# A change to a kernel

A Trainium2 kernel in Tile. Each change is traced through the code before it is run; then its result is given, and at the end why.

## The inputs

From the reference program:

~~~python
D_MODEL = 1024
BATCH = 1
SEQ = 256
DEPTH = 2
RET_HEADS = 4
RET_DK = 64
RET_DV = 128
RET_CHUNK = 128
ROPE_BASE = 10000.0
POOL_GROUPS = 4
POOL_DIM = 128
POOL_WINDOWS = (2, 4, 8, 16)
GDN_HEADS = 4
GDN_DK = 128
GDN_DV = 128
GDN_CONV = 4
GDN_CHUNK = 64
BRANCH_W = 512
N_BRANCH = 3
MOE_GROUPS = 4
MOE_EXPERTS_PER_GROUP = 4
MOE_TOP_K = 2
MOE_HIDDEN = 512
N_EXPERTS = MOE_GROUPS * MOE_EXPERTS_PER_GROUP
DEEPNORM_ALPHA = (2 * DEPTH) ** 0.25
DEEPNORM_BETA = (8 * DEPTH) ** -0.25
LN_EPS = 1e-5
RMS_EPS = 1e-6
IN_SIZES = (RET_HEADS * RET_DK, RET_HEADS * RET_DK, RET_HEADS * RET_DV, RET_HEADS * RET_DV,
            POOL_GROUPS * POOL_DIM,
            GDN_HEADS * GDN_DK, GDN_HEADS * GDN_DK, GDN_HEADS * GDN_DV, GDN_HEADS * GDN_DV,
            GDN_HEADS, GDN_HEADS,
            N_BRANCH * D_MODEL)
IN_COLS = sum(IN_SIZES)
kernel_name = "hybrid_retention_pool_gdn_hiermoe_deepnorm"
~~~

The reference program's inputs, by name, type and shape:

~~~text
x: float32 [1, 256, 1024]
w_in: float32 [2, 1024, 7176]
pool_w: float32 [2, 4, 128, 128]
pool_scale: float32 [2, 512]
conv_w: float32 [2, 4, 1536]
A_log: float32 [2, 4]
dt_bias: float32 [2, 4]
gdn_norm_w: float32 [2, 128]
w_branch: float32 [2, 3, 512, 1024]
w_out: float32 [2, 1024, 1024]
ln1_g: float32 [2, 1024]
ln1_b: float32 [2, 1024]
router_coarse_w: float32 [2, 1024, 4]
router_coarse_b: float32 [2, 4]
router_fine_w: float32 [2, 1024, 16]
router_fine_b: float32 [2, 16]
w_gate: float32 [2, 16, 1024, 512]
w_up: float32 [2, 16, 1024, 512]
w_down: float32 [2, 16, 512, 1024]
ln2_g: float32 [2, 1024]
ln2_b: float32 [2, 1024]
~~~

## The kernel

This version passes the check below. Parts that the changes do not touch are left out, as marked.

~~~python
import math
from contextlib import ExitStack
import numpy as np
import concourse.bass as bass
import concourse.tile as tile
from concourse import mybir
from concourse._compat import with_exitstack
F32 = mybir.dt.float32
F32R = mybir.dt.float32r
I32 = mybir.dt.int32
BF16 = mybir.dt.bfloat16
AF = mybir.ActivationFunctionType
ALU = mybir.AluOpType
AX = mybir.AxisListType
ET = mybir.EngineType
PSUM = bass.MemoryType.PSUM
P = 128
T = 256
D = 1024
DEPTH = 2
ALPHA = (2 * DEPTH) ** 0.25
LN_EPS = 1e-5
RMS_EPS = 1e-6
WINDOWS = (2, 4, 8, 16)
SLOTS = 32
NE = 16
BIG = 1e30
WIDE = P + SLOTS
COL = {"rqk": 0, "rv": 512, "rg": 1024, "pu": 1536, "gq": 2048, "gk": 2560, "gv": 3072, "gz": 3584,
       "ba": 4096, "gate": 4104}
GROUPS = (0, 2, 1, 3)
CONST = {}
CONST_W = 0
# ... lines 34 to 37 left out
FIRST_W = CONST["iota"][0]
# ... lines 39 to 48 left out
    def put(name, a):
        o, w = CONST[name]
        c[:, o:o + w] = np.asarray(a, np.float64).reshape(P, w)
# ... lines 52 to 86 left out
def trunk(ctx: ExitStack, tc: tile.TileContext, x, w_in, pool_w, pool_scale, conv_w, A_log, dt_bias, gdn_norm_w,
# ... lines 88 to 91 left out
    cpool = ctx.enter_context(tc.tile_pool(name="cpool", bufs=1))
    pool = ctx.enter_context(tc.tile_pool(name="pool", bufs=1))
    pa = ctx.enter_context(tc.tile_pool(name="pa", bufs=4, space=PSUM))
    pt = ctx.enter_context(tc.tile_pool(name="pt", bufs=3, space=PSUM))
    pg_ = ctx.enter_context(tc.tile_pool(name="pg", bufs=1, space=PSUM))
    uid = [0]
    def mk(shape, tag, dt=F32, bufs=1, pool_=None):
        uid[0] += 1
        return (pool_ or pool).tile(shape, dt, tag=tag, name=f"{tag}_{uid[0]}", bufs=bufs)
    def ps_a():
        return mk([P, 512], "a", bufs=4, pool_=pa)
    turn = [0]
    def ps_t():
        turn[0] += 1
        if turn[0] % 4 == 0:
            return mk([P, 512], "g", bufs=1, pool_=pg_)
        return mk([P, 512], "t", bufs=3, pool_=pt)
    def ps4():
        return ps_t().rearrange("p (h i) -> p h i", h=4)
    def ps2():
        return ps_t().rearrange("p (h i) -> p h i", h=2)
    def page(tag, dt=F32, bufs=1, n=1024):
        return mk([P, n], tag, dt, bufs)
    def h4(t):
        return t.rearrange("p (h i) -> p h i", h=4)
    def bh4(t):
        return t.rearrange("p (b h i) -> p b h i", b=2, h=4)
    def dump(name, ap):
        if name in dbg:
            nc.gpsimd.dma_start(dbg[name], ap)
    def small(tag, shape, dt=F32, bufs=1):
        return mk(shape, "s_" + tag, dt, bufs)
    xt = cpool.tile([P, 2, D], F32, name="xt")
    cst = cpool.tile([P, DENSE_0], F32, name="cst")
    R = [mk([P, 2048], f"R{i}") for i in range(5)]
# ... lines 127 to 137 left out
    def nxt(slots):
        slots.append(slots.pop(0))
        return slots[-1]
    def slots(dt):
        return [mk([P, 2048], n, dt) for n in ("X1", "X2", "W0", "W1")]
    def C(name):
        o, w = CONST[name]
        if o < DENSE_0:
            return cst[:, o:o + w]
        if o < DENSE_1:
            return Mb[8][:, o - DENSE_0:o - DENSE_0 + w]
        return Mb[9][:, o - DENSE_1:o - DENSE_1 + w]
    ident, lt, maskd, tri, ones = C("ident"), C("lt"), C("maskd"), C("tri"), C("ones")
# ... lines 151 to 158 left out
    chan = cpool.tile([P, 104], F32, name="chan")
    trib = cpool.tile([P, P], BF16, name="trib")
    onesb = cpool.tile([P, P], BF16, name="onesb")
    def load_prep():
        nc.sync.dma_start(cst[:, FIRST_W:], consts[:, FIRST_W:DENSE_0])
        prep = page("zs", bufs=2, n=512)
        nc.sync.dma_start(prep[0:96, 0:P], conv_w.rearrange("l i (c p) -> (l i c) p", p=P))
        nc.sync.dma_start(prep[96:104, 0:P], pool_scale.rearrange("l (g p) -> (l g) p", p=P))
        pch = ps_t()
        nc.vector.memset(onesb, 1.0)
        nc.tensor.transpose(pch[:, 0:104], prep[0:104, 0:P], ident[0:104, 0:104])
        nc.vector.tensor_copy(chan, pch[:, 0:104])
    ring = R[1:] + R[:1]
    def pieces(src, cond=None, slot=None):
        r = slot
        if r is None:
            r = ring.pop(0)
            ring.append(r)
        views, parts, at = [], [], 0
        for piece in r if type(r) is tuple else (r,):
            k = piece.shape[1] * src.shape[1] // 2048
            views.append(piece.rearrange("p (a b) -> p a b", a=k))
            parts.append(src[:, at:at + k, :])
            at += k
        def issue():
            for v, part in zip(views, parts):
                nc.sync.dma_start(v, part, **({} if cond is None else {"cond": cond}))
        return views, issue
    def unit(src):
        views, issue = pieces(src)
        issue()
        return views[0]
    def kp(ap2):
        return ap2.rearrange("(k p) c -> p k c", p=P)
    last_pow, last_eps = [None], [None]
    def rstd_of(src_var, n, eps, tag, tag_v=None):
        ve = small(tag_v or tag + "v", [P, n])
        last_eps[0] = nc.vector.tensor_scalar_add(ve, src_var, eps)
        r = small(tag, [P, n])
        last_pow[0] = nc.gpsimd.tensor_tensor(r, ve, C("mhalf")[:, 0:n], op=ALU.pow)
        return r
    def moments(b, halves):
        st = small("lnst", [P, 2, 6], bufs=2)
        mv = small("lnmv", [P, 2], bufs=2)
        for c in range(2):
            nc.vector.bn_stats(st[:, c, :], halves[c])
        nc.vector.bn_aggr(mv, st)
        return mv, rstd_of(mv[:, 1:2], 1, LN_EPS, *(("w1", "e2") if b else ("lnr", "lnrv")))
    def normalize(b, halves, mv, r, g_bc, b_bc, on_dve=(0, 1)):
# ... lines 208 to 217 left out
        for s, src in parts:
            nc.vector.scalar_tensor_tensor(xt[:, b, s], src, mv[:, 0:1], g_bc[:, s], op0=ALU.subtract, op1=ALU.mult)
        for s, src in parts:
            nc.vector.scalar_tensor_tensor(xt[:, b, s], xt[:, b, s], r, b_bc[:, s], op0=ALU.mult, op1=ALU.add)
    def bcast(t, src, n):
        nc.gpsimd.dma_start(t[:, 0:n], src.to_broadcast([P, n]))
        return t[:, 0:n]
    def transpose_rows(src, b, evac, after=None):
        s = src.rearrange("p (k c) -> p k c", k=8)
        for q in range(2):
            p = ps4()
            with tc.issue_after(after.ins) if after else ExitStack():
                for j in range(4):
                    done = nc.tensor.transpose(p[:, j, :], s[:, 4 * q + j, :], ident)
            after = done
            evac(p, slice(4 * q, 4 * q + 4), slice(b * P, (b + 1) * P))
        return done
    def split_evac(hi, lo):
        def f(p, ks, ts_):
            nc.scalar.copy(hi[:, ks, ts_], p)
            nc.vector.tensor_sub(lo[:, ks, ts_], p, hi[:, ks, ts_])
        return f
    def split_w(src, n=None):
        wh = nxt(whs)
        wl = nxt(wls)
        h, lo = (wh, wl) if n is None else (w.rearrange("p (k n) -> p k n", n=n) for w in (wh, wl))
        nc.scalar.copy(h, src)
        nc.vector.tensor_sub(lo, src, h)
        return wh, wl
    def mm3(acc, hi, lo, wh, wl, first, last):
        nc.tensor.matmul(acc, hi, wh, start=first, stop=False)
        nc.tensor.matmul(acc, lo, wh, start=False, stop=False)
        nc.tensor.matmul(acc, hi, wl, start=False, stop=last)
    def mh(t):
        return t[:, None, :].to_broadcast([P, 4, P])
    def flat(v):
        return v.rearrange("p a b -> p (a b)")
    tbs = [slice(0, P), slice(P, T)]
    for l in range(DEPTH):
# ... lines 257 to 260 left out
        done = None
        for b in range(2):
            done = transpose_rows(xt[:, b, :], b, split_evac(xh, xl), done)
        def proj(c0):
            acc = [ps_a(), ps_a()]
            for hf in range(2):
                u = lead.pop() if lead else unit(kp(w_in[l])[:, 4 * hf:4 * hf + 4, c0:c0 + 512])
                for q in range(2):
                    wh, wl = split_w(flat(u[:, 2 * q:2 * q + 2, :]))
                    for kk in range(2):
                        k = 4 * hf + 2 * q + kk
                        s = slice(kk * 512, kk * 512 + 512)
                        for b in range(2):
                            mm3(acc[b], xh[:, k, tbs[b]], xl[:, k, tbs[b]], wh[:, s], wl[:, s], k == 0, k == 7)
            return acc
        def gdn_conv(which, ci, cv):
            acc = proj(COL[which])
            tok = nxt(toks).rearrange("p (b c) -> p b c", b=2)
# ... lines 279 to 293 left out
                    def w(i):
                        c = l * 48 + i * 12 + ci * 4 + h
                        return chan[:, c:c + 1]
# ... lines 297 to 302 left out
        K = gdn_conv("gk", 1, h4(Mb[0][:, 0:1024]))
        Q = gdn_conv("gq", 0, h4(Mb[0][:, 1024:2048]))
        V = gdn_conv("gv", 2, h4(Mb[5][:, 0:1024]))
        def sm(tag, shape=None):
            return small(tag, shape or [P, 2, 4])
        wba = sm("wsm", [P, 8, 32])
# ... lines 309 to 328 left out
        def bc2(t):
            return t[:, None, :].to_broadcast([P, 2, 4])
# ... lines 331 to 350 left out
        for s, src in ((0, K), (1, Q)):
# ... lines 352 to 360 left out
        for hh in range(2):
# ... lines 362 to 374 left out
        U, E = bh4(Mb[1][:, 0:1024]), bh4(Mb[1][:, 1024:2048])
# ... lines 376 to 431 left out
        Ud, X, row, tmp = (page(t, bufs=2, n=512)[:, 0:P].rearrange("p (u i) -> p u i", u=8)
                           for t in ("t2", "t2", "zs", "zs"))
# ... lines 434 to 472 left out
        WT = bh4(Mb[0][:, 0:1024])
        UU = U
# ... lines 475 to 484 left out
        GO = bh4(Mb[5][:, 0:1024])
# ... lines 486 to 522 left out
        def new_y():
            return mk([P, 4, T], "yh", F32R), mk([P, 4, T], "yl", F32R)
        def lift(r, yh, yl):
# ... lines 526 to 550 left out
            return None if first else done
        def transpose_y(src, b, yh, yl):
            p = ps4()
            for h in range(4):
                nc.tensor.transpose(p[:, h, :], src[:, h, :], ident)
            nc.scalar.copy(yh[:, :, tbs[b]], p)
            nc.vector.tensor_sub(yl[:, :, tbs[b]], p, yh[:, :, tbs[b]])
        acc = proj(COL["rqk"])
        rtok = nxt(toks).rearrange("p (b c) -> p b c", b=2)
        for b in range(2):
            nc.scalar.copy(rtok[:, b, :], acc[b])
        acc = proj(COL["rv"])
        rv = bh4(Mb[7][:, 0:1024])
        for b in range(2):
            nc.scalar.copy(rv[:, b], h4(acc[b]))
        rot = Mb[6][:, 0:1024].rearrange("p (b c) -> p b c", b=2)
        qkT = Mb[6][:, 1024:2048].rearrange("p (j t) -> p j t", j=4)
        for b in range(2):
            src = rtok[:, b, :].rearrange("p (h s f) -> p h s f", h=8, s=2)
            dst = rot[:, b, :].rearrange("p (h s f) -> p h s f", h=8, s=2)
            xc = page("t2", bufs=2, n=512).rearrange("p (h s f) -> p h s f", h=8, s=2)
            xs = page("t2", bufs=2, n=512).rearrange("p (h s f) -> p h s f", h=8, s=2)
            nc.gpsimd.tensor_mul(xc, src, cosb[:, b, None, None, :].to_broadcast([P, 8, 2, 32]))
            (nc.vector if b else nc.gpsimd).tensor_mul(xs, src, sinb[:, b, None, None, :].to_broadcast([P, 8, 2, 32]))
            nc.vector.tensor_sub(dst[:, :, 0, :], xc[:, :, 0, :], xs[:, :, 1, :])
            nc.vector.tensor_add(dst[:, :, 1, :], xs[:, :, 0, :], xc[:, :, 1, :])
            p = ps4()
            for j in range(4):
                nc.tensor.transpose(p[:, j, :], rot[:, b, j * P:(j + 1) * P], ident)
            nc.scalar.copy(qkT[:, :, tbs[b]], p)
        nc.vector.tensor_scalar_mul(oss, oss, 1.0 / P)
        orr = rstd_of(oss.rearrange("p b h -> p (b h)"), 8, RMS_EPS, "orr")
# ... lines 583 to 585 left out
        sc1 = h4(page("t2", bufs=2, n=512))
        for hh in range(2):
            r = slice(64 * hh, 64 * hh + 64)
            p = ps2()
            p1 = ps_t()[:, 0:T].rearrange("p (h i) -> p h i", h=2)
            for hp in range(2):
                nc.tensor.matmul(p[:, hp, :], qkT[r, 2 + hp, 0:P], qkT[r, hp, :], start=True, stop=True)
                nc.tensor.matmul(p1[:, hp, :], qkT[r, 2 + hp, P:T], qkT[r, hp, P:T], start=True, stop=True)
            nc.vector.tensor_mul(sc0[:, hh::2, :], p, decay[:, hh::2, :])
            nc.vector.tensor_mul(sc1[:, hh::2, :], p1, decay[:, hh::2, 0:P])
        ro = bh4(Mb[6][:, 0:1024])
        rst, rmv = sm("rst", [P, 8, 6]), sm("rmv", [P, 8, 2])
        for b in range(2):
            p = ps4()
            for h in range(4):
                nc.tensor.matmul(p[:, h, :], sc0[:, h, tbs[b]], rv[:, 0, h, :], start=True, stop=b == 0)
                if b == 1:
                    nc.tensor.matmul(p[:, h, :], sc1[:, h, :], rv[:, 1, h, :], start=False, stop=True)
            nc.scalar.copy(ro[:, b], p)
            for h in range(4):
                nc.vector.bn_stats(rst[:, 4 * b + h, :], ro[:, b, h, :])
                nc.vector.bn_aggr(rmv[:, 4 * b + h, :], rst[:, 4 * b + h, :])
        rrs = rstd_of(rmv[:, :, 1], 8, LN_EPS, "rrs")
        acc = proj(COL["rg"])
        sg = bh4(Mb[6][:, 1024:2048])
        for b in range(2):
            nc.scalar.activation(sg[:, b], h4(acc[b]), AF.Silu)
        acc = proj(COL["pu"])
        pu = nxt(toks).rearrange("p (b c) -> p b c", b=2)
        for b in range(2):
            nc.scalar.copy(pu[:, b, :], acc[b])
        pw = h4(Mb[5][:, 1536:2048])
        nc.gpsimd.dma_start(pw, pool_w[l].rearrange("g c d -> c g d"))
        pT = sc0
        yh, yl = new_y()
        for q in range(2):
            p = ps2()
            for gg in range(2):
                gi = 2 * q + gg
                gs = slice(gi * P, (gi + 1) * P)
                nc.tensor.matmul(p[:, gg, 0:P], pu[:, 0, gs], band0[:, gi, 0:P], start=True, stop=True)
                nc.tensor.matmul(p[:, gg, P:T], pu[:, 0, gs], band0[:, gi, P:T], start=True, stop=False)
                nc.tensor.matmul(p[:, gg, P:T], pu[:, 1, gs], band1[:, gi, :], start=False, stop=True)
            nc.scalar.copy(pT[:, 2 * q:2 * q + 2, :], p)
            p = ps2()
            for gg in range(2):
# ... lines 632 to 639 left out
        for b in range(2):
            for h in range(4):
                nc.vector.tensor_scalar(ro[:, b, h, :], ro[:, b, h, :], rmv[:, 4 * b + h, 0:1],
                                        rrs[:, 4 * b + h:4 * b + h + 1], op0=ALU.subtract, op1=ALU.mult)
            nc.gpsimd.tensor_mul(ro[:, b], ro[:, b], sg[:, b])
        dump(f"ret{l}", ro)
        lift(1, yh, yl)
# ... lines 647 to 650 left out
        acc = proj(COL["gz"])
        nwb = bcast(sm("row", [P, P]), gdn_norm_w[l:l + 1, :], P)
        nwz = Dm
        for b in range(2):
            nc.scalar.activation(nwz[:, b], h4(acc[b]), AF.Silu)
            nc.gpsimd.tensor_mul(nwz[:, b], nwz[:, b], mh(nwb))
            for h in range(4):
                nc.vector.scalar_tensor_tensor(GO[:, b, h, :], GO[:, b, h, :], orr[:, b, h:h + 1], nwz[:, b, h, :],
# ... lines 659 to 665 left out
        mxh, mxl = xh, xl
        done = None
        for b in range(2):
            done = transpose_rows(mixed[b], b, split_evac(mxh, mxl), done)
        lng = bcast(nxt(toks), ln1_g[l:l + 1, :], D)
        lnb = bcast(nxt(toks), ln1_b[l:l + 1, :], D)
        acc = [[ps_a(), ps_a()], [ps_a(), ps_a()]]
        sides = [slice(0, 512), slice(512, 1024)]
        def mix(k, b, half, w):
            s = sides[half]
            mm3(acc[b][half], mxh[:, k, tbs[b]], mxl[:, k, tbs[b]], w[0][:, s], w[1][:, s], k == 0, k == 7)
        ws = []
        for u4 in range(4):
            u = unit(kp(w_out[l])[:, 2 * u4:2 * u4 + 2, :])
            if u4 == 2:
                whs.append(mk([P, 1024], "yh", F32R))
                wls += [mk([P, 1024], t, F32R) for t in ("yl", "mix1")]
            for kk in range(2):
                with tc.issue_after(lifted.ins):
                    ws.append(split_w(u[:, kk, :]))
            if u4 < 2:
                for k in (2 * u4, 2 * u4 + 1):
# ... lines 688 to 693 left out
        for half in range(2):
            for k in range(4, 8):
                mix(k, 1, half, ws[k])
        for b in range(2):
            for half in range(2):
                s = sides[half]
                nc.vector.scalar_tensor_tensor(xt[:, b, s], xt[:, b, s], ALPHA, acc[b][half], op0=ALU.mult, op1=ALU.add)
            halves = [xt[:, b, s] for s in sides]
            normalize(b, halves, *moments(b, halves), lng, lnb, (0, 1) if b else (0,))
        dump(f"x1_{l}", xt)
        acc = [[ps_a(), ps_a()], [ps_a(), ps_a()]]
        aid = small("row", [P, P])
        nc.gpsimd.tensor_scalar_mul(aid, ident, ALPHA)
        def start_acc(b, half, after=None):
            with tc.issue_after(after.ins) if after else ExitStack():
                nc.tensor.matmul(acc[b][half], aid, xt[:, b, half * 512:half * 512 + 512], start=True, stop=False)
        rbn, rb = small("rbn", [P, 20]), small("rb", [P, 20])
        nc.gpsimd.dma_start(rbn[:, 0:4], rc_b[l:l + 1, :].to_broadcast([P, 4]))
        nc.gpsimd.dma_start(rbn[:, 4:20], rf_b[l:l + 1, :].to_broadcast([P, 16]))
        for at, g in enumerate(GROUPS):
            nc.gpsimd.tensor_copy(rb[:, at:at + 1], rbn[:, g:g + 1])
            nc.gpsimd.tensor_copy(rb[:, 4 + 4 * at:8 + 4 * at], rbn[:, 4 + 4 * g:8 + 4 * g])
        X1, X2, W0, W1 = slots(F32)
        xT = X1.rearrange("p (k t) -> p k t", k=8)
        def ev32(p, ks, ts_):
            nc.scalar.copy(xT[:, ks, ts_], p)
        logits, part = mk([P, 512], "g", bufs=1, pool_=pg_), page("zs", bufs=2, n=512)
        plg = logits[:, T:T + 40].rearrange("p (b c) -> p b c", b=2)
        turned_b = None
        for b in range(2):
# ... lines 724 to 727 left out
            for i in range(2):
                for j in range(4):
                    k = 4 * i + j
                    scored = nc.tensor.matmul(logits[32 * j:32 * j + 32, tbs[b]], wr[:, k, :], xT[:, k, tbs[b]],
                                              start=i == 0, stop=i == 1, tile_position=(0, 32 * j))
            start_acc(0, 1, scored) if b else None
            nc.vector.tensor_copy(part[:, tbs[b]], logits[:, tbs[b]])
            routed = nc.tensor.matmul(plg[:, b, :], part[:, tbs[b]], selr, start=True, stop=True)
        lg = small("lg", [P, 2, 20])
        nc.vector.tensor_tensor(lg, plg, rb[:, None, :].to_broadcast([P, 2, 20]), op=ALU.add)
        start_acc(1, 0, routed)
        def b4(t):
            return t[:, :, None].to_broadcast([P, 2, 4])
        lg5 = lg.rearrange("p b (g e) -> p (b g) e", g=5)
        other = lg5[:, :, None, :].to_broadcast([P, 10, 4, 4])
        own = lg5[:, :, :, None].to_broadcast([P, 10, 4, 4])
        ge, gt = (page("ul", bufs=2, n=160).rearrange("p (b x) -> p b x", b=2) for _ in range(2))
        beat = small("beat", [P, 2, 5, 4])
        nc.vector.tensor_tensor(ge.rearrange("p b (g e o) -> p (b g) e o", g=5, e=4), other, own, op=ALU.is_ge)
        nc.vector.tensor_tensor(gt.rearrange("p b (g e o) -> p (b g) e o", g=5, e=4), other, own, op=ALU.is_gt)
        nc.vector.tensor_tensor(ge, ge, C("before")[:, None, :].to_broadcast([P, 2, 80]), op=ALU.mult)
        nc.vector.tensor_tensor(ge, ge, gt, op=ALU.max)
        nc.vector.tensor_reduce(beat.rearrange("p b g e -> p (b g e)"),
                                ge.rearrange("p b (x o) -> p (b x) o", o=4), axis=AX.X, op=ALU.add)
        ohg = small("ohg", [P, 2, 4])
        nc.vector.tensor_scalar(ohg, beat[:, :, 0, :], 0.0, None, op0=ALU.is_equal)
        fine = beat[:, :, 1:5, :]
        og = ohg[:, :, :, None].to_broadcast([P, 2, 4, 4])
        sel = small("sel", [P, 2, 4, 4], BF16)
        for b in range(2):
            nc.vector.scalar_tensor_tensor(sel[:, b].rearrange("p e g -> p g e"), fine[:, b], 1.5, og[:, b],
                                           op0=ALU.is_lt, op1=ALU.mult)
        sel = sel.rearrange("p b e g -> p (b e g)")
        pp = ps_t()[:, 0:48]
        nc.tensor.matmul(pp[:, 0:32], trib, sel, start=True, stop=False)
        nc.tensor.matmul(pp[:, 16:32], onesb, sel[:, 0:16], start=False, stop=True)
        nc.tensor.matmul(pp[:, 32:48], onesb, sel[:, 0:16], start=True, stop=False)
        counted = nc.tensor.matmul(pp[:, 32:48], onesb, sel[:, 16:32], start=False, stop=True)
        start_acc(1, 1, counted)
        pos = small("pos", [P, 2, 16])
        nc.vector.scalar_tensor_tensor(pos.rearrange("p b e -> p (b e)"), pp[:, 0:32], 1.0, sel, op0=ALU.add, op1=ALU.mult)
        base, own_pos = small("rrv", [P, 16]), small("rst", [P, 2, 16])
        nc.vector.tensor_scalar(base, pp[:, 32:48], float(SLOTS), float(P), op0=ALU.is_gt, op1=ALU.mult)
        nc.vector.tensor_tensor(own_pos, pos, base[:, None, :].to_broadcast([P, 2, 16]), op=ALU.subtract)
        G2 = page("t2", bufs=2, n=512).rearrange("p (i b e s) -> p i b e s", i=2, b=2, e=4)
        gT2 = mk([P, 2, T], "t2", F32R, 2)
        def quad_slots(q):
            G = G2[:, q % 2]
            if q == 0:
                for b in range(2):
                    nc.vector.tensor_tensor(G[:, b], own_pos[:, b, 0:4, None].to_broadcast([P, 4, SLOTS]),
                                            iota[:, None, 0:SLOTS].to_broadcast([P, 4, SLOTS]), op=ALU.is_equal)
            else:
                for b in range(2):
                    for e in range(4):
                        nc.gpsimd.tensor_scalar(G[:, b, e, :], iota[:, 0:SLOTS], own_pos[:, b, 4 * q + e:4 * q + e + 1], None,
                                                op0=ALU.is_equal)
            return [G[:, b].rearrange("p e s -> p (e s)") for b in range(2)]
        xks = [xt[:, b, :].rearrange("p (k c) -> p k c", k=8) for b in range(2)]
        xgs = [X1[:, 1024 * i:1024 * i + 1024].rearrange("p (k s) -> p k s", k=8) for i in range(2)]
        def gather(dst, picks, ks, turns, p, at=None):
            at = ks[0] if at is None else at
            width = dst.shape[2]
            view = p[:, 0:len(ks) * width].rearrange("p (k s) -> p k s", s=width)
            for i, k in enumerate(ks):
                for b in range(2):
                    done = nc.tensor.matmul(view[:, i, :], xks[b][:, k, :], picks[b], start=b == 0, stop=b == 1)
            if turns % 2:
                nc.vector.tensor_copy(dst[:, at:at + len(ks), :], view)
            else:
                nc.scalar.copy(dst[:, at:at + len(ks), :], view)
            return done
        Gq = quad_slots(0)
        cnt = small("cnt", [P, 16], I32)
        nc.vector.tensor_copy(cnt, pp[:, 32:48])
        for i in range(2):
            done = gather(xgs[0], Gq, [2 * i, 2 * i + 1], i, ps_t())
        plan, kind, top = small("rmv", [P, 16], I32), small("rr", [P, 16]), small("nmr", [P, 1])
        nc.vector.tensor_scalar(kind, pp[:, 32:48], 0.0, None, op0=ALU.is_gt)
        for at in (SLOTS, P):
            nc.vector.scalar_tensor_tensor(kind, pp[:, 32:48], float(at), kind, op0=ALU.is_gt, op1=ALU.add)
        nc.vector.tensor_copy(plan, kind)
        nc.vector.tensor_reduce(top, pp[:, 32:48], axis=AX.X, op=ALU.max)
        topi = small("topi", [P, 1], I32)
        nc.vector.tensor_copy(topi, top)
        scratch = page("zs", bufs=2, n=512)[:, 0:128]
        oh1, oh2, dif = (scratch[:, 32 * i:32 * i + 32].rearrange("p (b g e) -> p b g e", b=2, g=4)
                         for i in range(3))
        mx, ce, pg = small("mx", [P, 2]), small("ce", [P, 2, 4]), small("pg", [P, 2])
        e2, w1 = small("e2", [P, 2]), small("w1", [P, 2])
        for b in range(2):
            nc.vector.scalar_tensor_tensor(oh1[:, b], fine[:, b], 0.0, og[:, b], op0=ALU.is_equal, op1=ALU.mult)
            nc.vector.scalar_tensor_tensor(oh2[:, b], fine[:, b], 1.0, og[:, b], op0=ALU.is_equal, op1=ALU.mult)
        nc.vector.tensor_reduce(mx, lg[:, :, 0:4], axis=AX.X, op=ALU.max)
        nc.vector.tensor_sub(dif, oh2, oh1)
        nc.vector.tensor_sub(ce, lg[:, :, 0:4], b4(mx))
        nc.vector.tensor_mul(dif, dif, lg[:, :, 4:20].rearrange("p b (g e) -> p b g e", g=4))
        nc.scalar.activation(ce, ce, AF.Exp)
        nc.vector.tensor_reduce(e2, dif.rearrange("p b g e -> p b (g e)"), axis=AX.X, op=ALU.add)
        nc.vector.tensor_reduce(pg, ce, axis=AX.X, op=ALU.add)
        nc.scalar.activation(e2, e2, AF.Exp)
        ahead = small("brk", [P, 2])
        nc.scalar.activation(ahead, e2, AF.Silu)
        nc.vector.reciprocal(pg, pg)
        nc.vector.tensor_scalar_add(w1, e2, 1.0)
        nc.vector.reciprocal(w1, w1)
        nc.vector.tensor_mul(w1, w1, pg)
        nc.vector.tensor_mul(e2, e2, w1)
        comb = small("comb", [P, 2, 4, 4])
        for b in range(2):
            nc.vector.tensor_scalar_mul(oh1[:, b], oh1[:, b], w1[:, b:b + 1])
        for b in range(2):
            nc.vector.scalar_tensor_tensor(comb[:, b].rearrange("p e g -> p g e"), oh2[:, b], e2[:, b:b + 1], oh1[:, b],
                                           op0=ALU.mult, op1=ALU.add)
        comb = comb.rearrange("p b e g -> p b (e g)")
        dump(f"comb{l}", comb)
        dense_ring = list(ring)
        halves = (page("mix0"), mk([P, 1024], "W2"))
        ring[:] = [Mb[i] for i in (0, 1, 2, 3, 4, 8, 7, 9, 6, 5)] + ring + [halves, W0, W1, X2, T16]
        held = len(ring)
        units = []
        def weights(e, j):
            we_ = GROUPS[e % 4] * 4 + e // 4
            if j < 4:
                return kp((w_up if j % 2 else w_gate)[l, we_])[:, 4 * (j // 2):4 * (j // 2) + 4, :]
            return kp(w_down[l, we_])[:, 2 * (j - 4):2 * (j - 4) + 2, :]
        def expert_unit(i):
            e, j = divmod(i, 6)
            views, issue = pieces(weights(e, j), spv[e] > 0 if i >= held else None)
            units.append([v[:, k, :] for v in views for k in range(v.shape[1])])
            return issue
        def fetch(upto):
            while len(units) < min(upto, 6 * NE):
                expert_unit(len(units))()
        hh, hoT = (page("ul", bufs=2, n=512) for _ in range(2))
        y = page("yh")
        gg = small("wsm", [P, 2, P])
        with tc.issue_after(last_pow[0].ins):
            nc.gpsimd.memset(hh, 0.0)
            nc.gpsimd.memset(y, 0.0)
        turn[0] = 0
        gu_0, bank_t, bank_c, gu_1 = (ps_t() for _ in range(4))
        gus = [gu_1, gu_0]
        def weigh(h, r, src, w):
            nc.scalar.activation(h, src, AF.Identity, scale=w)
            nc.vector.scalar_tensor_tensor(r, src, w, h, op0=ALU.mult, op1=ALU.subtract)
        def picks(eng, e, start=0.0):
            for b in range(2):
                last = eng.tensor_scalar(gg[:, b, :], iota, start, pos[:, b, e:e + 1], op0=ALU.add, op1=ALU.is_equal)
            return last
        xo = [page("zs", bufs=2, n=512).rearrange("p (k s) -> p k s", k=4) for _ in range(2)]
        goT, wo = small("goT", [P, T], F32R), small("wo", [P, 1])
        def overflow(e, u, own, other):
            for i, p in enumerate((other, bank_c)):
                gather(xo[i], [gg[:, b, :] for b in range(2)], list(range(4 * i, 4 * i + 4)), i, p, 0)
            for j, p in enumerate((other, bank_c)):
                for k in range(8):
                    up = nc.tensor.matmul(p, xo[k // 4][:, k % 4, :], u[j + 2 * (k // 4)][k % 4], start=k == 0, stop=k == 7)
            nc.scalar.activation(hoT, other, AF.Silu)
            for s in (slice(0, T), slice(T, 2 * T)):
                nc.vector.tensor_mul(hoT[:, s], hoT[:, s], bank_c[:, s])
            with tc.issue_after(up.ins):
                for b in range(2):
                    nc.tensor.transpose(bank_t[:, tbs[b]], gg[:, b, :], ident)
                for b in range(2):
                    nc.tensor.matmul(bank_t[:, T:T + 1], gg[:, b, :], comb[:, b, e:e + 1], start=b == 0, stop=b == 1)
            nc.scalar.copy(goT, bank_t[:, 0:T])
            nc.vector.tensor_copy(wo, bank_t[:, T:T + 1])
            p = h4(other)
            for k in range(4):
                nc.tensor.transpose(p[:, k, :], hoT[:, k * P:(k + 1) * P], ident)
            nc.scalar.copy(h4(hoT)[:, 0:2], p[:, 0:2])
            nc.vector.tensor_copy(h4(hoT)[:, 2:4], p[:, 2:4])
            for half, p in enumerate((bank_c, own)):
                s = sides[half]
                for k in range(4):
                    nc.tensor.matmul(p, hoT[:, k * P:k * P + P], u[4 + k // 2][k % 2][:, s], start=k == 0, stop=k == 3)
                weigh(hi[:, s], lo[:, s], p, wo)
            for half, s in enumerate(sides):
                for yy in (hi, lo):
                    for b in range(2):
                        nc.tensor.matmul(acc[b][half], goT[:, tbs[b]], yy[:, s], start=False, stop=False)
        def gate_up(e):
            xg = xgs[e // 4 % 2]
            es = slice(e % 4 * SLOTS, (e % 4 + 1) * SLOTS)
            p = gus[e % 2]
            for k in range(8):
                for j in range(4):
                    c = (j % 2) * 256
                    nc.tensor.matmul(p[32 * j:32 * j + 32, 0:256], xg[:, k, es],
                                     units[6 * e + j // 2 + 2 * (k // 4)][k % 4][:, c:c + 256], start=k == 0, stop=k == 7,
                                     tile_position=(0, 32 * j))
            nc.scalar.activation(hh[64:128, 0:256], p[0:64, 0:256], AF.Silu)
            nc.vector.tensor_mul(hh[64:128, 256:512], hh[64:128, 0:256], p[64:128, 0:256])
        def turned(bank):
            p = bank[:, 0:128].rearrange("p (c s) -> p c s", c=2)
            for c in range(2):
                done = nc.tensor.transpose(p[:, c, :], hh[64:128, 256 + c * P:256 + (c + 1) * P], ident[64:128, 64:128])
            hT = small("hT", [P, 2, 2, SLOTS])
            nc.vector.tensor_copy(hT, p.rearrange("p c (f s) -> p f c s", f=2))
            return hT, done
        def down(e, hT, p=bank_t):
            ps = p if type(p) is list else [p] * 4
            for k in range(4):
                for j in range(4):
                    done = nc.tensor.matmul(ps[j][32 * j:32 * j + 32, 0:256], hT[:, k // 2, k % 2, :],
                                     units[6 * e + 4 + k // 2][k % 2][:, 256 * j:256 * j + 256], start=k == 0, stop=k == 3,
                                     tile_position=(0, 32 * j))
            if type(p) is list:
                return done
            ys = slice(32 * (e % 4), 32 * (e % 4) + 32)
            for j in range(4):
                dst, src = y[ys, 256 * j:256 * j + 256], p[32 * j:32 * j + 32, 0:256]
                nc.scalar.copy(dst, src)
            return done
        def slot_rows(G, q):
            p = bank_c
            for b in range(2):
                nc.tensor.transpose(p[:, tbs[b]], G[b], ident)
            for b in range(2):
                nc.tensor.matmul(p[:, T:T + 4], G[b], comb[:, b, 4 * q:4 * q + 4], start=b == 0, stop=b == 1)
            nc.scalar.copy(gT2[:, q % 2], p[:, 0:T])
            nc.vector.tensor_tensor(w4, p[:, T:T + 4], C("quad"), op=ALU.mult)
            nc.vector.tensor_reduce(wqs[q % 2], w4, axis=AX.X, op=ALU.add)
        def weighed(q):
            for half in range(2):
                s = slice(half * 512, half * 512 + 512)
                weigh(hi[:, s], lo[:, s], y[:, s], wqs[q % 2])
        def scatter(q):
            for half in range(2):
                s = slice(half * 512, half * 512 + 512)
                for yy in (hi, lo):
                    for b in range(2):
                        nc.tensor.matmul(acc[b][half], gT2[:, q % 2, tbs[b]], yy[:, s], start=False, stop=False)
        wqs, w4 = (small("mx", [P, 1]), small("pg", [P, 1])), small("ce", [P, 4])
        fetch(held)
        hi, lo = mk([P, D], "mix1", F32R), mk([P, D], "yl", F32R)
        Gs = {0: Gq, 1: quad_slots(1)}
        deciders = [ET.PE, ET.DVE, ET.Activation]
        def load(ap, engines=deciders):
            return nc.values_load_multi_w_load_instructions(
                ap, engines=engines, min_val=0, max_val=T,
                skip_runtime_bounds_check_because="a count of tokens, at most T")[1]
        def refetch(e):
            for j in range(6):
                pieces(weights(e, j), slot=ring[j])[1]()
        gather(xgs[0], Gq, [4, 5], 0, bank_t)
        done = gather(xgs[0], Gq, [6, 7], 1, bank_c)
        with tc.issue_after(done.ins):
            most = load(topi[0:1, :], deciders + [ET.SP])[0]
            with tc.If(most > WIDE):
                for e in range(NE):
                    with tc.If(load(cnt[0:1, e:e + 1], deciders + [ET.SP])[0] > WIDE):
                        refetch(e)
                        picks(nc.vector, e, float(WIDE))
                        overflow(e, units[0:6], *gus)
                refetch(0)
        spv = load(cnt[0:1, :], [ET.SP])
        picks(nc.gpsimd, 0)
        k, hT = load(plan[0:1, 0:1])[0], None
        for e in range(NE):
            q = e // 4
            own, other = gus[e % 2], gus[(e + 1) % 2]
            if e % 4 == 2:
                slot_rows(Gs[q], q)
            with tc.If((k & 1) > 0):
                gate_up(e)
            if q < 3:
                gather(xgs[(q + 1) % 2], Gs[q + 1], [2 * (e % 4), 2 * (e % 4) + 1], e, bank_c)
            with tc.If(k > 1):
                overflow(e, units[6 * e:6 * e + 6], own, other)
            if e + 1 < NE:
                picked = picks(nc.gpsimd, e + 1)
            if e % 4 == 1 and q:
                weighed(q - 1)
            downed = down(e - 1, hT) if e else done
            with tc.issue_after(downed.ins):
                hT, placed = turned(own)
            if e % 4 == 1 and q:
                scatter(q - 1)
            fetch(6 * e + 4 + held)
            if e + 1 < NE:
                with tc.issue_after(placed.ins):
                    k = load(plan[0:1, e + 1:e + 2])[0]
            if e % 4 == 3 and q < 2:
                with tc.issue_after(picked.ins):
                    Gs[q + 2] = quad_slots(q + 2)
        front, last = slice(0, 96), slice(96, 128)
        for s in sides:
            weigh(hi[front, s], lo[front, s], y[front, s], wqs[1][front])
        banks = gus + [bank_t, bank_c]
        downed = down(NE - 1, hT, banks)
        with tc.issue_after(downed.ins):
            for b in range(2):
                for half, s in enumerate(sides):
                    for yy in (hi, lo):
                        nc.tensor.matmul(acc[b][half], gT2[front, 1, tbs[b]], yy[front, s], start=False, stop=False)
        for j in range(4):
            s = slice(256 * j, 256 * j + 256)
            weigh(hi[last, s], lo[last, s], banks[j][32 * j:32 * j + 32, 0:256], wqs[1][last])
        for b in range(2):
            for half, s in enumerate(sides):
                for yy in (hi, lo):
                    nc.tensor.matmul(acc[b][half], gT2[last, 1, tbs[b]], yy[last, s], start=False, stop=yy is lo)
        gb = ring[0]
        ring[:] = [r for r in ring if any(r is x_ for x_ in R)]
        lng, lnb = gb[:, 0:1024], gb[:, 1024:2048]
        nc.sync.dma_start(lng, ln2_g[l:l + 1, :].to_broadcast([P, D]))
        nc.sync.dma_start(lnb, ln2_b[l:l + 1, :].to_broadcast([P, D]))
        stats = [moments(b, acc[b]) for b in range(2)]
        with tc.issue_after(last_eps[0].ins):
            for b in range(2):
                normalize(b, acc[b], *stats[b], lng, lnb, (0,) if b else (0, 1))
        dump(f"x2_{l}", xt)
    for b in range(2):
        for s in (slice(0, 512), slice(512, 1024)):
            (nc.scalar if b else nc.sync).dma_start(out[0, b * P:(b + 1) * P, s], xt[:, b, s])
_INS = ["x", "w_in", "pool_w", "pool_scale", "conv_w", "A_log", "dt_bias", "gdn_norm_w", "w_branch", "w_out",
        "ln1_g", "ln1_b", "router_coarse_w", "router_coarse_b", "router_fine_w", "router_fine_b",
        "w_gate", "w_up", "w_down", "ln2_g", "ln2_b"]
_OUTS = [((1, T, D), "float32")]
def kernel(**inputs):
    import concourse.bacc as _bacc
    from concourse.bass_utils import run_bass_kernel_spmd as _run
    nc = _bacc.Bacc("TRN2", target_bir_lowering=False, num_devices=1)
    arrays, args = {}, []
    inputs = dict(inputs, consts=make_consts())
    for name in _INS + ["consts"]:
        a = np.ascontiguousarray(inputs[name])
        arrays[f"in_{name}_dram"] = a
        args.append(nc.dram_tensor(f"in_{name}_dram", a.shape, mybir.dt.from_np(a.dtype), kind="ExternalInput").ap())
    for i, (shape, dtype) in enumerate(_OUTS):
        dt = mybir.dt.from_np(np.dtype(dtype))
        args.append(nc.dram_tensor(f"out_{i}_dram", shape, dt, kind="ExternalOutput").ap())
    with tile.TileContext(nc) as tc:
        trunk(tc, *args)
    r = _run(nc, [arrays], core_ids=[0])
    return r.results[0]["out_0_dram"]
~~~

## The check

Each version is built for the chip and then run in the instruction-level simulator with its race detector on. The run must end, and the outputs must be finite and agree with the reference within bounds. A version can fail by a data race, a semaphore race, a deadlock, NaN or inf, wrong values, a read of memory that it has not written, or a refusal by the build. The simulator fills memory that was never written with NaN and refuses most reads of bytes that still belong to an earlier tile. Tile gives a tile its slot at its first write; tiles of one tag take their slots in the order in which the code first writes them, while other ready work may be reordered; a deadlock over slots is found when the kernel is built.

## Change 1, to the kernel above

~~~diff
--- before.py
+++ after.py
@@ -845,20 +845,24 @@
         halves = (page("mix0"), mk([P, 1024], "W2"))
         ring[:] = [Mb[i] for i in (0, 1, 2, 3, 4, 8, 7, 9, 6, 5)] + ring + [halves, W0, W1, X2, T16]
         held = len(ring)
-        units = []
+        units, fetched = [[None] * 6 for _ in range(NE)], [0]
         def weights(e, j):
             we_ = GROUPS[e % 4] * 4 + e // 4
             if j < 4:
                 return kp((w_up if j % 2 else w_gate)[l, we_])[:, 4 * (j // 2):4 * (j // 2) + 4, :]
             return kp(w_down[l, we_])[:, 2 * (j - 4):2 * (j - 4) + 2, :]
-        def expert_unit(i):
-            e, j = divmod(i, 6)
-            views, issue = pieces(weights(e, j), spv[e] > 0 if i >= held else None)
-            units.append([v[:, k, :] for v in views for k in range(v.shape[1])])
-            return issue
+        def place(i):
+            pair, r = divmod(i, 12)
+            return (2 * pair + r // 4, r % 4) if r < 8 else (2 * pair + (r - 8) // 2, 4 + r % 2)
+        def rows_of(views):
+            return [v[:, k, :] for v in views for k in range(v.shape[1])]
         def fetch(upto):
-            while len(units) < min(upto, 6 * NE):
-                expert_unit(len(units))()
+            while fetched[0] < min(upto, 6 * NE):
+                e, j = place(fetched[0])
+                views, issue = pieces(weights(e, j), spv[e] > 0 if fetched[0] >= held else None)
+                units[e][j] = rows_of(views)
+                issue()
+                fetched[0] += 1
         hh, hoT = (page("ul", bufs=2, n=512) for _ in range(2))
         y = page("yh")
         gg = small("wsm", [P, 2, P])
@@ -907,39 +911,35 @@
                 for yy in (hi, lo):
                     for b in range(2):
                         nc.tensor.matmul(acc[b][half], goT[:, tbs[b]], yy[:, s], start=False, stop=False)
-        def gate_up(e):
-            xg = xgs[e // 4 % 2]
-            es = slice(e % 4 * SLOTS, (e % 4 + 1) * SLOTS)
-            p = gus[e % 2]
+        def gate_up(pair):
+            p = gus[pair % 2]
             for k in range(8):
                 for j in range(4):
-                    c = (j % 2) * 256
-                    nc.tensor.matmul(p[32 * j:32 * j + 32, 0:256], xg[:, k, es],
-                                     units[6 * e + j // 2 + 2 * (k // 4)][k % 4][:, c:c + 256], start=k == 0, stop=k == 7,
+                    e = 2 * pair + j % 2
+                    nc.tensor.matmul(p[32 * j:32 * j + 32, :], xgs[e // 4 % 2][:, k, e % 4 * SLOTS:(e % 4 + 1) * SLOTS],
+                                     units[e][j // 2 + 2 * (k // 4)][k % 4], start=k == 0, stop=k == 7,
                                      tile_position=(0, 32 * j))
-            nc.scalar.activation(hh[64:128, 0:256], p[0:64, 0:256], AF.Silu)
-            nc.vector.tensor_mul(hh[64:128, 256:512], hh[64:128, 0:256], p[64:128, 0:256])
-        def turned(bank):
-            p = bank[:, 0:128].rearrange("p (c s) -> p c s", c=2)
-            for c in range(2):
-                done = nc.tensor.transpose(p[:, c, :], hh[64:128, 256 + c * P:256 + (c + 1) * P], ident[64:128, 64:128])
-            hT = small("hT", [P, 2, 2, SLOTS])
-            nc.vector.tensor_copy(hT, p.rearrange("p c (f s) -> p f c s", f=2))
+            nc.scalar.activation(hh[64:128, :], p[0:64, :], AF.Silu)
+            nc.vector.tensor_mul(hh[64:128, :], hh[64:128, :], p[64:128, :])
+        def turned(pair):
+            p = gus[pair % 2][:, 0:256].rearrange("p (k s) -> p k s", k=4)
+            for k in range(4):
+                done = nc.tensor.transpose(p[:, k, :], hh[64:128, k * P:(k + 1) * P], ident[64:128, 64:128])
+            hT = xo[0][:, :, 0:64]
+            nc.vector.tensor_copy(hT, p)
             return hT, done
-        def down(e, hT, p=bank_t):
-            ps = p if type(p) is list else [p] * 4
+        def down(pair, hT):
             for k in range(4):
                 for j in range(4):
-                    done = nc.tensor.matmul(ps[j][32 * j:32 * j + 32, 0:256], hT[:, k // 2, k % 2, :],
-                                     units[6 * e + 4 + k // 2][k % 2][:, 256 * j:256 * j + 256], start=k == 0, stop=k == 3,
-                                     tile_position=(0, 32 * j))
-            if type(p) is list:
-                return done
-            ys = slice(32 * (e % 4), 32 * (e % 4) + 32)
+                    e = 2 * pair + j // 2
+                    done = nc.tensor.matmul(bank_t[32 * j:32 * j + 32, :], hT[:, k, 32 * (j // 2):32 * (j // 2) + 32],
+                                            units[e][4 + k // 2][k % 2][:, sides[j % 2]], start=k == 0, stop=k == 3,
+                                            tile_position=(0, 32 * j))
+            return done
+        def store(pair):
             for j in range(4):
-                dst, src = y[ys, 256 * j:256 * j + 256], p[32 * j:32 * j + 32, 0:256]
-                nc.scalar.copy(dst, src)
-            return done
+                at = 64 * (pair % 2) + 32 * (j // 2)
+                nc.scalar.copy(y[at:at + 32, sides[j % 2]], bank_t[32 * j:32 * j + 32, :])
         def slot_rows(G, q):
             p = bank_c
             for b in range(2):
@@ -968,9 +968,13 @@
             return nc.values_load_multi_w_load_instructions(
                 ap, engines=engines, min_val=0, max_val=T,
                 skip_runtime_bounds_check_because="a count of tokens, at most T")[1]
-        def refetch(e):
-            for j in range(6):
-                pieces(weights(e, j), slot=ring[j])[1]()
+        def refetch(which):
+            u = []
+            for i, (e, j) in enumerate(which):
+                views, issue = pieces(weights(e, j), slot=ring[i])
+                issue()
+                u.append(rows_of(views))
+            return u
         gather(xgs[0], Gq, [4, 5], 0, bank_t)
         done = gather(xgs[0], Gq, [6, 7], 1, bank_c)
         with tc.issue_after(done.ins):
@@ -978,57 +982,69 @@
             with tc.If(most > WIDE):
                 for e in range(NE):
                     with tc.If(load(cnt[0:1, e:e + 1], deciders + [ET.SP])[0] > WIDE):
-                        refetch(e)
+                        u = refetch([(e, j) for j in range(6)])
                         picks(nc.vector, e, float(WIDE))
-                        overflow(e, units[0:6], *gus)
-                refetch(0)
+                        overflow(e, u, *gus)
+                refetch([place(i) for i in range(6)])
         spv = load(cnt[0:1, :], [ET.SP])
         picks(nc.gpsimd, 0)
-        k, hT = load(plan[0:1, 0:1])[0], None
-        for e in range(NE):
-            q = e // 4
-            own, other = gus[e % 2], gus[(e + 1) % 2]
-            if e % 4 == 2:
-                slot_rows(Gs[q], q)
-            with tc.If((k & 1) > 0):
-                gate_up(e)
+        kinds = load(plan[0:1, 0:2])
+        for pair in range(NE // 2):
+            q, second = divmod(pair, 2)
+            own, other = gus[pair % 2], gus[(pair + 1) % 2]
+            last_pair = pair == NE // 2 - 1
+            some = (kinds[0] | kinds[1]) & 1
+            with tc.If(some > 0):
+                gate_up(pair)
             if q < 3:
-                gather(xgs[(q + 1) % 2], Gs[q + 1], [2 * (e % 4), 2 * (e % 4) + 1], e, bank_c)
-            with tc.If(k > 1):
-                overflow(e, units[6 * e:6 * e + 6], own, other)
-            if e + 1 < NE:
-                picked = picks(nc.gpsimd, e + 1)
-            if e % 4 == 1 and q:
+                for i in range(2):
+                    done = gather(xgs[(q + 1) % 2], Gs[q + 1], [4 * second + 2 * i, 4 * second + 2 * i + 1], i,
+                                  bank_c[:, 256 * i:256 * i + 256])
+            for i in range(2):
+                e = 2 * pair + i
+                with tc.If(kinds[i] > 1):
+                    overflow(e, units[e], own, other)
+                if e + 1 < NE:
+                    picked = picks(nc.gpsimd, e + 1)
+            fetch(12 * pair + 8 + held)
+            if q and not second:
                 weighed(q - 1)
-            downed = down(e - 1, hT) if e else done
-            with tc.issue_after(downed.ins):
-                hT, placed = turned(own)
-            if e % 4 == 1 and q:
-                scatter(q - 1)
-            fetch(6 * e + 4 + held)
-            if e + 1 < NE:
-                with tc.issue_after(placed.ins):
-                    k = load(plan[0:1, e + 1:e + 2])[0]
-            if e % 4 == 3 and q < 2:
+            with tc.issue_after(done.ins):
+                hT, done = turned(pair)
+            with tc.issue_after(done.ins):
+                if second:
+                    slot_rows(Gs[q], q)
+                elif q:
+                    scatter(q - 1)
+            if last_pair:
+                break
+            with tc.If(some > 0):
+                down(pair, hT)
+                store(pair)
+            fetch(12 * pair + 12 + held)
+            with tc.issue_after(done.ins):
+                kinds = load(plan[0:1, 2 * pair + 2:2 * pair + 4])
+            if second and q < 2:
                 with tc.issue_after(picked.ins):
                     Gs[q + 2] = quad_slots(q + 2)
-        front, last = slice(0, 96), slice(96, 128)
+        front, last = slice(0, 64), slice(64, 128)
+        downed = down(NE // 2 - 1, hT)
         for s in sides:
             weigh(hi[front, s], lo[front, s], y[front, s], wqs[1][front])
-        banks = gus + [bank_t, bank_c]
-        downed = down(NE - 1, hT, banks)
         with tc.issue_after(downed.ins):
             for b in range(2):
                 for half, s in enumerate(sides):
                     for yy in (hi, lo):
                         nc.tensor.matmul(acc[b][half], gT2[front, 1, tbs[b]], yy[front, s], start=False, stop=False)
-        for j in range(4):
-            s = slice(256 * j, 256 * j + 256)
-            weigh(hi[last, s], lo[last, s], banks[j][32 * j:32 * j + 32, 0:256], wqs[1][last])
+        nc.gpsimd.memset(gT2[front, 1].bitcast(F32), 0.0)
+        for half, s in enumerate(sides):
+            for i in range(2):
+                r, at = slice(64 + 32 * i, 96 + 32 * i), 64 * i + 32 * half
+                weigh(hi[r, s], lo[r, s], bank_t[at:at + 32, :], wqs[1][r])
         for b in range(2):
             for half, s in enumerate(sides):
                 for yy in (hi, lo):
-                    nc.tensor.matmul(acc[b][half], gT2[last, 1, tbs[b]], yy[last, s], start=False, stop=yy is lo)
+                    nc.tensor.matmul(acc[b][half], gT2[:, 1, tbs[b]], yy[:, s], start=False, stop=yy is lo)
         gb = ring[0]
         ring[:] = [r for r in ring if any(r is x_ for x_ in R)]
         lng, lnb = gb[:, 0:1024], gb[:, 1024:2048]
~~~

### Trace

1. The diff, hunk by hunk.
- Hunk 1: `units` becomes a 16×6 table. `place` reorders fetches by pair (8 gate/up units, then 4 down units). It touches `ring` slots and the `cond` on `spv[e]`.
- Hunk 2: `gate_up` takes two experts, N=512, in `gus[pair%2]`. The product is written in place over all 512 columns of `hh[64:128]`. `turned` does 4 transposes into `gus[pair%2][:, 0:256]`. `hT` becomes `xo[0][:, :, 0:64]`. `down` fills `bank_t` whole, and `store` copies it to `y`.
- Hunk 3: `refetch` returns its own views, and slots 0–5 are restored in `place` order.
- Hunk 4: the loop runs over 8 pairs with two `kinds`, gathers into halves of `bank_c`, new fetch bounds, `down` and `store` under an `If`. The tail adds a GpSimd memset of `gT2[front, 1]` through an F32 bitcast and ends with 128-row matmuls.

2. `place`. i=0..3 gives (0,0..3), i=4..7 gives (1,0..3), 8→(0,4), 9→(0,5), 10→(1,4), 11→(1,5), and 95→(15,5). Each (e,j) occurs once.

3. Ring reuse. `held` = 10 + 5 + 5 = 20, and unit i lands in slot i mod 20.
- Pair p reads units 12p..12p+11. The previous trip's `fetch(12(p-1)+12+20)` has reached 12p+20, so no table entry is None.
- `fetch(12p+28)` overwrites the slots of units below 12p+8, the gate/up units of pair p. Their readers, `gate_up` and both `overflow`, stand above that call.
- `fetch(12p+32)` overwrites units 12p+8..12p+11, and it follows `down`.
- Pair 0: units 20–27 go to slots 0–7, units 28–31 to slots 8–11. Pair 5: the bound 88 overwrites units 60–67; the bound 92 overwrites 68–71. Pair 6: the bound is capped at 96, so units 92–95 overwrite 72–75, all gate/up units of pair 6.
- `gb = ring[0]` after 96 rotations is slot 16, W0, a whole page holding unit 76, which pair 6 has finished with.

4. Skipped fetches. With `spv[e]` = 0 the DMA is skipped, yet `gate_up` runs if the partner expert needs the slot path.
- Were the slot bytes written under that name? All 20 slots are filled without a condition by `fetch(held)`, so they hold earlier finite weights.
- For the empty expert `pos` = 0, `base` = 0, `own_pos` = 0. The gathered columns are then zero, or finite if iota starts at 0; make_consts is left out. The weight from `comb` is 0 for that expert either way.
- The unconditional last `down(7)` reads finite stale units as well.

5. `gate_up` indices. j=0: expert 2p, unit 0/2, gate. j=1: expert 2p+1, gate. j=2,3: units 1/3, up. Silu of `p[0:64]` gives the gates [e0,e1], and `p[64:128]` gives the ups [e0,e1]. They match. Each group owns one quadrant of the bank, and 512 fp32 is one bank. The `tensor_mul` has one PSUM input and one SBUF input. Expert 2p+1 lies in the same quad, so `xgs[q%2]` is correct.

6. Gathers. second=0 gives ks [0,1],[2,3]; second=1 gives [4,5],[6,7]. The width is 128, so each view is 256 columns, the size of the slice passed.
- The second gather's `start` clears the bits of the whole bank. The first gather's groups are closed by then, and the data stays. Inside a gather each b=0,1 group closes before the next opens.
- ScalarE evacuates one half and VectorE the other. Both are the same tile, and Tile serializes same-bank pairs of different engines.

7. Can `overflow` destroy `own` before the Silu reads it? The Silu and multiply are in the earlier `If`, so they precede it in trace order. `turned` writes `own` afterwards from `hh`, which `overflow` leaves alone (it uses `hoT`). `gg` holds picks(2p) at i=0 and picks(2p+1) at i=1, each issued right after the previous `If`.

8. `hT` inside `xo[0]`.
- Shapes: [128,4,64] on both sides. `hT[:, k, 0:32]` is expert 2p and `32:64` is expert 2p+1, for hidden chunk k. `units[e][4+k//2][k%2]` is w_down row chunk k.
- Can `overflow` clobber it? Both overflows of the pair come before `turned`, and `down` now runs in the same trip.
- Reads cover only columns 0:64, which the copy writes.
- The slot: the first traced write of `xo[0]` is still in the `most > WIDE` block, then `xo[1]`. The two `zs` slots are freed by `part` and `scratch`, whose last readers (`routed`, `comb`) do not depend on that block. `xo[0]` now lives until `down(7)`. The next `zs` tile belongs to the next layer.

9. `down` and `store`. j gives expert 2p + j//2 and side j%2, in quadrant j. `store` row `at` = 64(p%2) + 32(j//2) = 32·(e%4), the slot order of G. When `some` = 0, `y` keeps the memset zeros or older finite rows, with weight 0.

10. Quad timing.
- `slot_rows(q)` at pair 2q+1 writes `wqs[q%2]` and `gT2[:, q%2]`.
- `weighed(q)` at pair 2q+2 follows `store(2q+1)` and precedes `store(2q+2)`. `scatter(q)` follows in the same trip.
- `overflow` also writes `hi` and `lo`, but finishes with them before `weighed`.
- `Gs[q+2]` overwrites `G2[:, q%2]` at the end of pair 2q+1, after `slot_rows(q)` read it, and is first used at pair 2q+2.
- Pairs 1 and 3 make Gs[2] and Gs[3], used at pairs 2–3 and 4–5 for gathers and at pairs 5 and 7 for rows.

11. Tail values.
- Front rows 0:64 are experts 12 and 13 from `store(6)`, weighed with `wqs[1]` from pair 7.
- `at` = 64i + 32·half is quadrant j = 2i + half, matching `down`. Rows 64+32i are experts 14 and 15.
- After the memset the 128-row matmuls add zero times finite `hi[front]`, so nothing is counted twice. Tile orders the memset after the front matmuls that read those bytes.

12. Tail legality.
- `weigh`'s `scalar_tensor_tensor` has `h` and the pointer `w` both starting at r.start, and `src` in PSUM. NCC_IBIR297 compares SBUF inputs only, so it is met.
- All matmuls into `acc` start at array row 0. The Trainium skill (PSUM — Partial Sum Buffer) says matmuls complete in program order. Keeping K=128 avoids a second row tile writing the same bank.
- The memset targets SBUF, which GpSimd may write. GpSimd's neighbour before it is `picks(15)`, which touches other bytes.
- Its output is typed F32 while the matmul reads `gT2` as F32R. Every other writer of F32R tiles here writes the F32R view. The bit pattern 0 is zero in both types. On whether the build requires an F32R-typed producer, the Trainium skill does not say.

13. Conditions. `kind` is 0 for an empty expert, 1 up to 32 tokens, 2 up to 128, 3 above. `(k0|k1)&1` is set when either needs the slot path. A partner of kind 2 has `base` = 128, so its `own_pos` is negative and it gets no slots. `some` is reused in a second `If` before `kinds` is reloaded, and PE, DVE and ACT all hold it. The bodies use only those engines.

14. Weighing. Ring reuse, indices, lifetimes and PSUM groups all close on printed lines. The open risks are at build time: the F32 memset feeding an F32R matmul, and the register expression `|`. The riskiest new access is the reuse of ring slots by the mid-trip fetch. It is closed by `fetch(12 * pair + 8 + held)`, which stops short of the down units and stands after both overflows. The version should pass.

Verdict before the run: it passes the check (chance of passing: 66 in 100).

### Result

The version passed the check. It also gave the right result on a Trainium2 chip.

## Why change 1 passed

A near version failed with a data race:

~~~text
PsumBankConflict: PSUM bank conflict (core 0): PE WRITE(a_212_2131) and the earlier PE WRITE(a_212_2131) both use PSUM bank 0, partitions 0-31, and nothing orders them: the earlier instruction is PE instruction #2012 and engine PE is only synchronized with PE instructions through #2010. PSUM collision: two Tensor Engine matmuls from different row tiles (stationary operands at SBUF partitions 0 and 64, tiling mode 64x128) write the same PSUM bank quadrant (partitions 0-127 and 0-127) without ordering. The PE array runs different row tiles of one tiling mode concurrently; on trn2 this is NRT error 1004 (PSUM_COLLISION) at 4 or more fp32 columns per matmul and silently wrong sums at 1-2 columns [cut]
~~~

From that version to this one:

~~~diff
--- before.py
+++ after.py
@@ -1037,4 +1037,5 @@
                     for yy in (hi, lo):
                         nc.tensor.matmul(acc[b][half], gT2[front, 1, tbs[b]], yy[front, s], start=False, stop=False)
+        nc.gpsimd.memset(gT2[front, 1].bitcast(F32), 0.0)
         for half, s in enumerate(sides):
             for i in range(2):
@@ -1044,5 +1045,5 @@
             for half, s in enumerate(sides):
                 for yy in (hi, lo):
-                    nc.tensor.matmul(acc[b][half], gT2[last, 1, tbs[b]], yy[last, s], start=False, stop=yy is lo)
+                    nc.tensor.matmul(acc[b][half], gT2[:, 1, tbs[b]], yy[:, s], start=False, stop=yy is lo)
         gb = ring[0]
         ring[:] = [r for r in ring if any(r is x_ for x_ in R)]
~~~

The riskiest place was the tail. With pairs, the last quad splits at `slice(0, 64), slice(64, 128)`, and both halves accumulate into the same `acc[b][half]` banks.

The near version used `gT2[last, 1, tbs[b]]`, a 64-row operand at partition 64, after `gT2[front, 1, tbs[b]]`, a 64-row operand at partition 0. The message names stationary operands at partitions 0 and 64 in tiling mode 64x128, writing tile `a_212_2131` in bank 0, with PE #2012 unordered. It quotes no source lines, but the repair removes only the operand at partition 64 from the second loop, and the version then passes, so these two loops are the pair.

The deciding rule is in the message and in the Trainium skill (PSUM — Partial Sum Buffer), which agree. Different row tiles of one tiling mode must not write one bank quadrant at once, and software must order them. Tile gives two PE instructions queue order only.

The passing version reads `gT2[:, 1, tbs[b]]` and `yy[:, s]`: 128 rows from partition 0, so no matmul into `acc` has a row tile that starts at partition 64. `nc.gpsimd.memset(gT2[front, 1].bitcast(F32), 0.0)` zeroes rows 0–63, so experts 12 and 13 are not added twice.

The original kernel split at 96. Operands of 96 and 32 rows are likely not two tiles of one mode; no run isolates this. The near version on the chip: not run.

The trace in hindsight. Step 12 decided it: "Keeping K=128 avoids a second row tile writing the same bank". Step 11 covered the double count. Step 3's claims recount: slot 16 holds unit 76, because 76 mod 20 = 16.

Two statements are too strong. Step 14 calls the reuse of ring slots the riskiest new access, but the near version failed in the tail. Step 13 says that a kind 2 partner's `own_pos` is negative, but with exactly 128 tokens the last one can be 0, which takes no slot only if `iota` does not contain 0. Neither changes the verdict.

Some steps rested on left-out lines. Step 3's `held` = 20 takes `ring` as five entries, with `lift` partly unprinted and the lines that set up `lead` left out. Steps 4 and 13 rest on `iota`. Step 12's "Every other writer of F32R tiles" covers printed lines only.

The result settles both doubts of step 14. The build accepted the F32-view memset feeding F32R matmuls and the `|` expression, and the chip run gave the right result. Whether the inputs enter the `most > WIDE` path is not shown.

To carry over. When a change moves a partition split so that matmuls with 64-row operands starting at 0 and 64 accumulate into one PSUM bank, check that they are ordered or merged into one 128-row matmul. If they are merged, check that rows already added are zeroed in one operand.
